# A change to a kernel

A Trainium2 kernel in raw Bass. Each change is traced through the code before it is run; then its result is given, and at the end why.

## The inputs

From the reference program:

~~~python
D_MODEL = 2048
BATCH = 1
SEQ = 256
DEPTH = 1
N_MIXERS = 4
Q_BLOCK = 128
EPS = 1e-6
FOX_HEADS = 16
FOX_HEAD_DIM = D_MODEL // FOX_HEADS
LRU_WIDTH = 2688
LRU_BLOCKS = 16
LRU_BLOCK_DIM = LRU_WIDTH // LRU_BLOCKS
CONV_WIDTH = 4
LRU_C = 8.0
SB_HEADS = 16
SB_HEAD_DIM = D_MODEL // SB_HEADS
MLSTM_HEADS = 4
MLSTM_QK_DIM = D_MODEL // 2 // MLSTM_HEADS
MLSTM_V_DIM = D_MODEL // MLSTM_HEADS
MLSTM_CHUNK = 64
MLSTM_M_INIT = -1e30
D_FF = 4 * D_MODEL
N_ATT_HEADS = 8
HEAD_DIM = 128
ATT_WIDTH = N_ATT_HEADS * HEAD_DIM
MOBA_BLOCK = 256
MOBA_TOPK = 3
Q_CHUNK = 128
N_SGU_GROUPS = 8
SGU_GROUP_DIM = 128
SGU_WIDTH = N_SGU_GROUPS * SGU_GROUP_DIM
SGU_CHUNK = 128
IN_SPLITS = (ATT_WIDTH, ATT_WIDTH, ATT_WIDTH, ATT_WIDTH,
             SGU_WIDTH, SGU_WIDTH, SGU_WIDTH,
             D_MODEL, D_MODEL)
IN_WIDTH = 4 * ATT_WIDTH + 3 * SGU_WIDTH + 2 * D_MODEL
NEG_INF = -1e30
_drawn_inputs = setup_inputs
def setup_inputs(seed=0):
    out = dict(first_inputs(seed))
    for name, value in second_inputs(seed + 1).items():
        if name != "x":
            out[name + "_2"] = value
    return out
def setup_inputs(seed=0):
    import zlib
    import numpy as np
    out = dict(_drawn_inputs(seed))
    spreads = {}
    factors = {'norm_g_2': 8.0,
     'q_norm_g_2': 25.024,
     'k_norm_g_2': 26.042,
     'sgu_norm_g_2': 27.012,
     'b_spatial_2': 4.703}
    for name, (base, spread) in spreads.items():
        noise = np.random.default_rng([zlib.crc32(name.encode()), seed]).standard_normal(out[name].shape)
        drawn = base * np.exp(spread * noise) if base else spread * noise
        out[name] = __import__('jax').numpy.asarray(drawn.astype(out[name].dtype))
    for name, factor in factors.items():
        out[name] = (out[name] * factor).astype(out[name].dtype)
    return out
~~~

## The kernel

This version passes the check below. Parts that the changes do not touch are left out, as marked.

~~~python
import collections
from contextlib import ExitStack
import concourse.bass as bass
from concourse import mybir
ALU = mybir.AluOpType
ACT = mybir.ActivationFunctionType
AX = mybir.AxisListType
F32 = mybir.dt.float32
F32R = mybir.dt.float32r
P = 128
TOK = 256
NT = TOK // P
D = 2048
KT = D // P
FOX_HEADS = 16
MOBA_HEADS = 8
FF_GROUPS = 4
CHUNK = 1024
RING = 4
TILE_CHUNKS = 2
GROUP_CHUNKS = 8
GROUP_COLS = 512
WIDE_CHUNKS = 16
PAIR_ORDER = (0, 1, 4, 2, 5, 3, 6, 7)
SEVEN_PAIRS = (4, 5, 6)
SEVEN_AT = (4, 8, 12)
# ... lines 27 to 32 stand in the diff
GELU_CUBE = 0.044715
GELU_SCALE = 0.7978845608028654
CLOCK_STEPS = 19
TURNED_BLOCKS = [(0, 1), (1, 2), (2, 4), (4, 6), (6, 8), (8, 10), (10, 12), (12, 16)]
# ... lines 37 to 39 left out
Forms = collections.namedtuple("Forms", "w_raw w_hi w_lo x_raw x_hi x_lo part")
FIRST = {}
for _name, _n in PHASES:
    FIRST[_name] = sum(n for m, n in PHASES[:len(FIRST)])
# ... lines 44 to 47 left out
GROUPS_BEFORE = {"fox_v": 0, "fox_out": 4, "mlp_head": 8, "mlp": 10, "qkv": 19, "gates": 24, "proj_b": 32,
# ... lines 49 to 61 left out
def build(nc, stream, x, x_turned, fox_w_f, fox_b_f, norm_rows, norm_cols, w_spatial, b_spatial, head_cols, out):
    fox_scratch = nc.dram_tensor("cum_rows", (FOX_HEADS, TOK), F32, kind="Internal").ap()
    with ExitStack() as ctx:
        def sb(name, shape, dt=F32):
            return ctx.enter_context(nc.sbuf_tensor(name, shape, dt))
        def sem(name):
            return ctx.enter_context(nc.semaphore(name))
# ... lines 69 to 71 left out
        res = sb("res", [P, NT, D])
        h_both = sb("h_both", [P, KT, 2 * TOK], F32R)
        a_base = nc.sbuf_base
        a_both = sb("a_both", [P, KT, 2 * TOK], F32R)
        h_hi, a_hi = [both[:, :, 0:TOK] for both in (h_both, a_both)]
        h_lo, a_lo = [both[:, :, TOK:2 * TOK] for both in (h_both, a_both)]
# ... lines 78 to 115 left out
        group_sum = wide[:, 0:NT * D].rearrange("p (t n) -> p t n", t=NT)
# ... lines 117 to 133 left out
        gate_flat = gate[:, :, :].rearrange("p t n -> p (t n)")
# ... lines 135 to 143 left out
        scaled = nc.alloc_sbuf_tensor_at("scaled", [P, 3, GROUP_COLS], F32, offset=bias_base)
        addend = [scaled[:, n, :] for n in range(3)] + [gate_flat[:, 7680:8192]]
# ... lines 146 to 148 left out
            return nc.alloc_sbuf_tensor_at(name, [P, *shape], dt, offset=a_base + 4 * at)
        h_part = [gate_flat[:, 2048 + n * 512:2560 + n * 512] for n in range(4)]
        h_raw = [h_part[q + 1].rearrange("p (f t) -> p f t", f=4) for q in range(STEPS)]
        h_sum = [gate_flat[:, 2048 + b * 256:2304 + b * 256] for b in range(2)]
# ... lines 153 to 158 stand in the diff
        u_gelu = gate_flat[:, 2048:4096].rearrange("p (g t) -> p g t", g=8)
        w_s = gate_flat[:, 4096:5120].rearrange("p (g t) -> p g t", g=8)
        b_s = gate_flat[:, 5120:6144].rearrange("p (g t) -> p g t", g=8)
        gelu_a = gate_flat[:, 6144:7168].rearrange("p (t n) -> p t n", t=NT)
        gelu_b = gate_flat[:, 7168:8192].rearrange("p (t n) -> p t n", t=NT)
        head_h = gate_flat[:, 1024:3072].rearrange("p (t n) -> p t n", t=NT)
        uz_a = [gate_flat[:, 6144 + b * 256:6400 + b * 256] for b in range(2)]
        uz_b = [gate_flat[:, 6656 + b * 256:6912 + b * 256] for b in range(2)]
        uz_x = [gate_flat[:, 7680 + b * 256:7936 + b * 256] for b in range(2)]
        mixed = gate_flat[:, 7168:7424]
        vb_head = [gate_flat[:, 7424:7680].rearrange("p (t n) -> p t n", t=NT), v_head]
        za_silu = rowg[:, :].rearrange("p (g t) -> p g t", g=8)
        bank = [ctx.enter_context(nc.psum_tensor(f"bank{n}", [P, 512], F32)) for n in range(8)]
        tile_sum = bank[0:2]
        group_bank = [bank[2:4], bank[4:6]]
        gate_bank = [bank[2:4], bank[0:2]]
# ... lines 175 to 180 stand in the diff
        turned = bank[7]
        mix_bank = bank[6:8]
        def turn_bank(s):
            return bank[(6, 7, 0, 1)[s % 4]]
# ... lines 185 to 189 left out
        def norm_gain(norm, kt):
# ... lines 191 to 196 left out
        chunk_done = sem("chunk_done")
        half_group_done = sem("half_group_done")
        tile_taken = [sem("tile_taken0"), sem("tile_taken1")]
        group_taken = [sem("group_taken0"), sem("group_taken1")]
# ... lines 201 to 271 left out
        form_hi_ready = sem("form_hi_ready")
        form_lo_ready = sem("form_lo_ready")
        forms_done = sem("forms_done")
        x_form_step = sem("x_form_step")
        x_form_hi_ready = sem("x_form_hi_ready")
        x_form_ready = sem("x_form_ready")
        join_step = sem("join_step")
        addend_ready = sem("addend_ready")
        added = [[sem(f"added{t}{n}") for n in range(2)] for t in range(NT)]
# ... lines 281 to 318 left out
        gate_taken = [sem("gate_taken0"), sem("gate_taken1")]
# ... lines 320 to 322 left out
        merged_hi = sem("merged_hi")
        merged_ready = sem("merged_ready")
        out_ready = sem("out_ready")
        stored = sem("stored")
        block = ctx.enter_context(nc.Block())
        @block.sync
        def _(sp):
# ... lines 330 to 334 left out
            def load_res(n):
                block_cols = slice(n * GROUP_COLS, (n + 1) * GROUP_COLS)
                sp.dma_start(res[:, :, block_cols], x_rows[:, :, block_cols]).then_inc(res_in[n], 16)
            def load_turned(n):
# ... lines 339 to 341 left out
                sp.dma_start(gate_flat[:, here], x_turned[:, there]).then_inc(x_feat_in[n], 16)
            def load_half(c, half):
                half_cols = slice(half * GROUP_COLS, (half + 1) * GROUP_COLS)
                sp.dma_start(raw[:, c, half_cols], stream[c, :, half_cols]).then_inc(first_landed[2 * c + half], 16)
# ... lines 346 to 356 left out
            for j in range(1, 4):
                for slot in range(RING):
                    sp.wait_ge(lo_ready, j * RING + (slot + 1 - RING))
                    load(j * RING + slot, slot)
                    if (j, slot) in ((1, 0), (1, 1)):
                        load_turned(6 + slot)
                    if (j * RING + slot) in (6, 8, 10, 12):
                        load_res((j * RING + slot - 6) // 2)
            with sp.Fori(4, N_CHUNKS // RING) as j:
# ... lines 366 to 376 stand in the diff
            def feature_tile(c, slot, taken, b):
                pe.wait_ge(tile_taken[b], taken + 1)
                for half in range(TILE_CHUNKS):
                    pe.wait_ge(hi_ready, c + (half + 1))
# ... lines 381 to 383 left out
                for half in range(TILE_CHUNKS):
                    pe.wait_ge(lo_ready, c + (half + 1))
                    for k in range(8):
                        mm = pe.matmul(tile_sum[b][:, 0:TOK], w_lo[:, slot + half, k * P:(k + 1) * P],
                                       h_both[:, 8 * half + k, 0:TOK], start=False, stop=half == 1 and k == 7)
                    mm.then_inc(chunk_done, 1)
            def group_chunk(c, slot, j, dst, x_hi, x_lo, chunks=GROUP_CHUNKS, k0=0):
                pe.wait_ge(lo_ready, c + 1)
                last = j == chunks - 1
# ... lines 393 to 395 left out
                for k, t in steps:
                    w = slice(k * GROUP_COLS, (k + 1) * GROUP_COLS)
                    tt = slice(t * P, (t + 1) * P)
                    parts = ((x_hi, w_hi), (x_lo, w_hi), (x_hi, w_lo))
                    for n, (xt, wt) in enumerate(parts):
                        mm = pe.matmul(dst[t][:, :], xt[:, k0 + 2 * j + k, tt], wt[:, slot, w],
                                       start=j == 0 and k == 0 and n == 0, stop=last and k == 1 and n == 2)
                    if last and k == 1 and t == 0:
                        mm.then_inc(half_group_done, 1)
                mm.then_inc(chunk_done, 1)
            def half_chunk(c, slot, j, dst, x_hi, x_lo, t, between={}):
                pe.wait_ge(lo_ready, c + 1)
                tt = slice(t * P, (t + 1) * P)
                for k in range(2):
# ... lines 410 to 412 left out
                    parts = ((x_hi, w_hi), (x_lo, w_hi), (x_hi, w_lo))
                    for n, (xt, wt) in enumerate(parts):
                        mm = pe.matmul(dst[t][:, :], xt[:, 2 * j + k, tt], wt[:, slot, w],
                                       start=j == 0 and k == 0 and n == 0,
                                       stop=j == GROUP_CHUNKS - 1 and k == 1 and n == 2)
                if t == 1:
                    mm.then_inc(chunk_done, 1)
                elif j == GROUP_CHUNKS - 1:
                    mm.then_inc(half_group_done, 1)
# ... lines 422 to 429 left out
            def group_pair(c, taken, x_hi, x_lo, before={}, after={}):
                group(c, 0, taken, x_hi, x_lo, before, after)
                group(c + GROUP_CHUNKS, 1, taken, x_hi, x_lo)
# ... lines 433 to 435 left out
            def opening_chunk(j):
                def products(k, xt, wt, first=False):
                    w = slice(k * GROUP_COLS, (k + 1) * GROUP_COLS)
                    for t in range(NT):
                        mm = pe.matmul(group_bank[0][t][:, :], xt[:, 2 * j + k, t * P:(t + 1) * P], wt[:, j % RING, w],
# ... lines 441 to 564 left out
            for k in range(KT):
                mm = pe.matmul(turned[:, :], f_cols[:, k, :], h_both[:, k, :], start=k == 0, stop=k == KT - 1)
            mm.then_inc(f_done, 1)
            def rows_of_rstd(norm):
                pe.wait_ge(diag_ready, norm)
                for t in range(NT):
                    mm = pe.matmul(score[:, t * P:(t + 1) * P], ones[:, :], rstd_diag[:, t, :],
                                   start=True, stop=True)
                mm.then_inc(rows_done, 1)
            def turn_gates():
                pe.wait_ge(f_rows_ready, 2)
                for t in range(NT):
                    mm = pe.matmul(turned[:, 256 + 16 * t:272 + 16 * t], f_rows[:, t * P:(t + 1) * P], f_fold,
# ... lines 578 to 610 left out
            group_pair(FIRST["fox_out"], 2, a_hi, a_lo, before={j: heads_in(j) for j in range(8)},
                       after={1: tail((turn_probs, 14), (scores, 15)), 3: tail((weigh_values, 14)),
# ... lines 613 to 615 left out
            def turn_head(g):
# ... lines 617 to 619 left out
                for b in range(2):
                    for q in range(2):
                        for t in range(NT):
                            f0 = g * GROUP_COLS + (2 * b + q) * P
                            mm = pe.transpose(bank[6 + b][:, q * TOK + t * P:q * TOK + (t + 1) * P],
                                              head_h[:, t, f0:f0 + P], ident[:, :])
                    mm.then_inc(head_turned, 1)
# ... lines 627 to 632 left out
            def hidden_in(g, kt):
                if g == 0 and kt < HEAD_TILES:
                    pe.wait_ge(head_ready, kt + 1)
                else:
                    pe.wait_ge(ff_ready, g * 16 + kt - 7)
            def cols_of(n):
                return slice(n * GROUP_COLS, (n + 1) * GROUP_COLS)
            def product(dst, x_parts, w_parts, start=False, stop=False):
                pe.matmul(dst[:, :], x_parts[0], w_parts[0], start=start, stop=False)
                pe.matmul(dst[:, :], x_parts[1], w_parts[0], start=False, stop=False)
# ... lines 643 to 649 stand in the diff
                    for n in range(2):
                        if first and 2 * t + n in bank_free:
# ... lines 652 to 657 stand in the diff
            def seven_products(c, j, q, w, plain, seven, x, forms, x_formed):
                kt = 2 * SEVEN_PAIRS[q]
                slot = j % RING
                first, last = q == 0, q == STEPS - 1
                def x_block(k, t):
                    return [part[:, kt + k, t * P:(t + 1) * P] for part in x]
                def x_form(f):
                    return [part[:, q, f, :] for part in (forms.x_hi, forms.x_lo)]
                def w_form(f):
                    return [part[:, f, :] for part in (forms.w_hi, forms.w_lo)]
                pe.wait_ge(lo_ready, c + j + 1)
                product(seven[0], x_block(0, 0), w_block(slot, 0), first, last)
                pe.wait_ge(x_form_ready, x_formed + q + 1)
                product(seven[1], x_form(0), w_block(slot, 1), first, last).then_inc(chunk_done, 1)
                pe.wait_ge(lo_ready, c + j + 2)
                product(plain[0], x_block(1, 0), w_block(slot + 1, 0))
                product(plain[1], x_form(3), w_block(slot + 1, 1)).then_inc(chunk_done, 1)
                pe.wait_ge(form_lo_ready, STEPS * w + q + 1)
                product(seven[3], x_form(2), w_form(1), first, last)
                product(seven[2], x_form(1), w_form(0), first, last)
                product(plain[2], x_block(1, 1), w_form(2)).then_inc(forms_done, 1)
            def joined(w):
                pe.wait_ge(join_step, 8 * w + 2)
            def fifth_read(w):
                return lambda: pe.wait_ge(join_step, 8 * w + 4)
            def wide_group(g, n):
                c = FIRST["mlp"] + g * 64 + 32 + 16 * n
                w = 2 * g + n
                plain, seven = plain_bank[n], seven_bank[n]
# ... lines 687 to 690 left out
                for j in range(0, WIDE_CHUNKS, 2):
                    pair = PAIR_ORDER[j // 2]
                    if n == 0:
                        hidden_in(g, 2 * pair + 1)
                    if j in SEVEN_AT:
                        if w:
                            pe.wait_ge(join_step, 8 * w)
                        else:
                            for b in range(2):
                                pe.wait_ge(group_taken[b], 6)
# ... lines 701 to 706 left out
            def qkv_group(i):
                c = FIRST["qkv"] + 16 + 16 * i
                w = WIDE_GROUPS + i
                plain, seven = h_bank[i % 2], h_seven[i % 2]
# ... lines 711 to 714 left out
                for j in range(0, WIDE_CHUNKS, 2):
                    pair = PAIR_ORDER[j // 2]
# ... lines 717 to 751 left out
            with pe.Fori(0, 4) as i:
                for b in range(2):
                    pe.wait_ge(w_s_ready, 1)
                    pe.wait_ge(vb_head_ready, i * 2 + (b + 1))
                    for t in range(NT):
                        mm = pe.matmul(mix_bank[b][:, t * P:(t + 1) * P], vb_head[b][:, t, :], one(w_s, i * 2 + b),
# ... lines 758 to 765 left out
            def gate_head(h, b, taken, first):
                c = FIRST["gates"] + h * 8
                n = h + FOX_HEADS
                pe.wait_ge(gate_taken[b], taken)
                for j in range(GROUP_CHUNKS):
                    group_chunk(c + j, j % RING, j, gate_bank[b], h_hi, h_lo)
                    if j == 1:
# ... lines 773 to 775 left out
                        for q in range(4):
                            mm = pe.transpose(turned[:, q * P:(q + 1) * P], qk_norm[:, q, :], ident[:, :])
                        mm.then_inc(qk_turned, 1)
# ... lines 779 to 781 left out
            pe.wait_ge(join_step, 8 * (WIDE_GROUPS + QKV_WIDE))
# ... lines 783 to 789 left out
            def turn_merged(n):
                pe.wait_ge(merged_f, 2 * n + 2)
                if n >= 1:
                    pe.wait_ge(merged_ready, 4 * n)
                for b in range(2):
                    for q in range(2):
                        for t in range(NT):
                            f0 = (2 * b + q) * P
                            mm = pe.transpose(bank[6 + b][:, q * TOK + t * P:q * TOK + (t + 1) * P],
                                              merged[n % 2][:, t, f0:f0 + P], ident[:, :])
                    mm.then_inc(merged_turned, 1)
            def project(name, n, taken, k0, after={}):
                pe.wait_ge(gate_taken[n % 2], taken)
                for j in range(4):
                    group_chunk(FIRST[name] + 4 * n + j, j, j, gate_bank[n % 2], a_hi, a_lo, 4, k0)
                    if j in after:
                        after[j]()
            pe.wait_ge(sgu_ready, 8)
            for n in range(4):
                project("proj_b", n, 5 + n // 2, 8,
                        {1: lambda: weigh_values(FOX_HEADS + MOBA_HEADS - 1)} if n == 0 else {})
# ... lines 811 to 822 stand in the diff
                act.wait_ge(chunk_done, c + 1)
                act.wait_ge(raw_landed[slot], lap * 16 + 16)
                nc.scalar.activation(w_hi[:, slot, :], raw[:, slot, :], ACT.Copy).then_inc(hi_ready, 1)
            def splits(c, lap, slots):
                for s in slots:
                    split(c + s, s, lap)
# ... lines 829 to 835 left out
            def norm_half(norm, s, k):
                kt = 2 * (norm_step(s)[1] if norm else s) + k
                nc.scalar.activation(h_hi[:, kt, step_tokens(norm, s)], norm_source(norm, s, k), ACT.Copy,
                                     scale=norm_gain(norm, kt)).then_inc(xt_hi, 1)
# ... lines 840 to 845 left out
            def keep_probT(n):
                act.wait_ge(t_done, n + 1)
                nc.scalar.activation(probT[:, :], turned[:, 0:384], ACT.Copy).then_inc(probT_ready, 1)
            def fox_att_hi(n):
                act.wait_ge(pv_done, n + 1)
                nc.scalar.activation(one(a_hi, n), pv_sum[:, 0:TOK], ACT.Copy).then_inc(att_hi, 1)
            act.dma_start(raw[:, 0, 0:GROUP_COLS], stream[0, :, 0:GROUP_COLS]).then_inc(first_landed[0], 16)
# ... lines 853 to 945 left out
            def next_split(k):
                split(k, k % RING, k // RING + 1)
# ... lines 948 to 1000 left out
            def head_to_hi(g):
                for b in range(2):
                    act.wait_ge(head_turned, 2 * g + b + 1)
                    for q in range(2):
                        nc.scalar.activation(a_hi[:, 4 * g + 2 * b + q, :], bank[6 + b][:, q * TOK:(q + 1) * TOK],
                                             ACT.Copy).then_inc(head_hi, 1)
# ... lines 1007 to 1014 left out
            def mlp_tiles(g, i):
                c = FIRST["mlp"] + g * 64
                lap = g * 16 + (FIRST["mlp"] // RING + 1)
                for b in range(2):
# ... lines 1019 to 1022 left out
                    nc.scalar.activation(one(a_hi, i * 2 + b), relu2[b], ACT.Copy).then_inc(ff_hi, 1)
# ... lines 1024 to 1026 left out
                    if b == 1 and isinstance(i, int) and i in SEVEN_PAIRS:
                        q = SEVEN_PAIRS.index(i)
                        act.wait_ge(x_form_step, 4 * (STEPS * g + q) + 4)
                        if g:
                            act.wait_ge(forms_done, 2 * STEPS * g)
                        nc.scalar.activation(x_form_hi[:, q, :, :], x_form_raw, ACT.Copy).then_inc(x_form_hi_ready, 1)
            def wide_form(w, q, forms):
                step = STEPS * w + q
                act.wait_ge(form_step, 4 * step + 4)
                if step:
                    act.wait_ge(forms_done, step)
                nc.scalar.activation(forms.w_hi[:, :, :], forms.w_raw, ACT.Copy).then_inc(form_hi_ready, 1)
            def wide_split(c, w, j, forms, seven):
                ahead = j + RING
                if ahead in SEVEN_AT:
                    act.wait_ge(form_step, 4 * (STEPS * w + SEVEN_AT.index(ahead)) + 2)
                next_split(c + j)
# ... lines 1044 to 1053 stand in the diff
                for j in range(WIDE_CHUNKS):
                    wide_split(c, w, j, mlp_forms, seven_bank[n])
                    if n == 1 and j < 2:
                        scale_addends(w - 1, j)
            def scale_addends(w, t):
                for n in range(2):
                    block = 2 * t + n
                    act.wait_ge(join_step, 8 * w + block + 5)
                    nc.scalar.activation(addend[block], addend[block], ACT.Copy,
# ... lines 1063 to 1065 left out
            def ff_square(n, t):
                number = square_number(n, t)
                if n < 2:
                    act.wait_ge(added[t][n], 16 * WIDE_GROUPS)
# ... lines 1070 to 1089 left out
            for j in range(7):
                next_split(c + 48 + j)
                if j < 2:
                    scale_addends(WIDE_GROUPS - 1, j)
# ... lines 1094 to 1096 left out
            for t in range(NT):
                ff_square(2, t)
            next_split(c + 55)
            for j in range(4):
# ... lines 1101 to 1108 stand in the diff
                next_split(c + 4 + m)
                res_square(2, 2 * m)
                res_square(2, 2 * m + 1)
            for m in range(4):
                next_split(c + 8 + m)
                if m >= 2:
                    h_forms_hi(m - 2)
            h_forms_hi(2)
# ... lines 1117 to 1121 left out
            for n in range(2):
                act.wait_ge(rstd_ready, 3)
                for t in range(NT):
                    m = 2 * n + t
                    cols_n = slice(n * GROUP_COLS, (n + 1) * GROUP_COLS)
# ... lines 1127 to 1133 left out
                act.sem_inc(group_taken[n], 1)
# ... lines 1135 to 1148 left out
            def qkv_squares(i, block, half):
                t, n = divmod(block, 2)
                if half == 0:
                    act.wait_ge(join_step, 8 * (WIDE_GROUPS + i) + block + 5)
# ... lines 1153 to 1167 left out
            def qkv_part(i, at):
                block, piece = divmod(at, 3)
# ... lines 1170 to 1187 left out
            with act.Fori(0, 4) as i:
                for b in range(2):
                    g = i * 2 + b
                    c, lap = uz_chunks(0, i, b)
# ... lines 1192 to 1197 left out
            with act.Fori(0, 4) as i:
                for b in range(2):
                    g = i * 2 + b
                    c, lap = uz_chunks(1, i, b)
# ... lines 1202 to 1207 left out
            with act.Fori(0, 4) as i:
                for b in range(2):
                    g = i * 2 + b
                    c, lap = uz_chunks(2, i, b)
# ... lines 1212 to 1215 left out
            def moba_att_hi(n):
                act.wait_ge(att_f_ready, n - 15)
                nc.scalar.activation(one(a_hi, n - FOX_HEADS), att_f[:, :], ACT.Copy).then_inc(att_hi, 1)
            def gate_head(h, b, first):
                n = h + FOX_HEADS
                c = FIRST["gates"] + h * 8
                lap = h * 2 + (FIRST["gates"] // RING + 1)
# ... lines 1223 to 1237 left out
                act.sem_inc(gate_taken[b], 1)
# ... lines 1239 to 1246 left out
            def merged_to_hi(n):
                for b in range(2):
                    act.wait_ge(merged_turned, 2 * n + b + 1)
                    for q in range(2):
                        nc.scalar.activation(h_hi[:, 4 * n + 2 * b + q, :], bank[6 + b][:, q * TOK:(q + 1) * TOK],
                                             ACT.Copy, scale=0.5).then_inc(merged_hi, 1)
            c = FIRST["proj_b"]
            for k in range(16):
                next_split(c + k)
                if k == 1:
                    moba_att_hi(FOX_HEADS + MOBA_HEADS - 1)
            c = FIRST["proj_a"]
            for k in range(16):
                next_split(c + k)
# ... lines 1261 to 1270 stand in the diff
                dve.wait_ge(hi_ready, c + (RING + 1))
                nc.vector.tensor_tensor(w_lo[:, slot, :], raw[:, slot, :], w_hi[:, slot, :].bitcast(F32),
                                        ALU.subtract).then_inc(lo_ready, 1)
            def rests(c, slots):
                for s in slots:
                    rest(c + s, s)
# ... lines 1277 to 1281 left out
            def norm_half(norm, s, k):
                kt = 2 * (norm_step(s)[1] if norm else s) + k
# ... lines 1284 to 1287 left out
            def soften(n, add):
                dve.wait_ge(s_done, n + 1)
                nc.vector.tensor_tensor(logit[:, :], score[:, 0:384], add[:, :], ALU.add).then_inc(logit_ready, 1)
# ... lines 1291 to 1310 left out
            for s in (*tile_taken, *group_taken, *gate_taken):
                dve.sem_inc(s, 1)
# ... lines 1313 to 1327 left out
            def keep_v(n):
                g = n % 2
                dve.wait_ge(chunk_done, FIRST["fox_v"] + 8 * (n + 1))
                cols_n = slice(n * GROUP_COLS, (n + 1) * GROUP_COLS)
# ... lines 1332 to 1565 left out
            def outer_sums(step, c, slot, forms):
                for s in range(2):
                    dve.wait_ge(raw_landed[slot + s], 16 * (c // RING) + 16)
                if step:
                    dve.wait_ge(form_lo_ready, step)
                b11, b12, b21, b22 = w_blocks(slot)
                nc.vector.tensor_tensor(forms.w_raw[:, 1, :], b22, b12, ALU.subtract).then_inc(form_step, 1)
                nc.vector.tensor_tensor(b12, b12, b11, ALU.subtract).then_inc(form_step, 1)
            def inner_sum(step, slot, forms):
                b11, diff, b21, b22 = w_blocks(slot)
                dve.wait_ge(form_step, 4 * step + 2)
                nc.vector.tensor_tensor(forms.w_raw[:, 0, :], b22, diff, ALU.subtract).then_inc(form_step, 1)
            def last_sum(step, slot, forms):
                b11, diff, b21, b22 = w_blocks(slot)
                dve.wait_ge(form_step, 4 * step + 3)
                nc.vector.tensor_tensor(forms.w_raw[:, 2, :], b21, forms.w_raw[:, 0, :],
                                        ALU.subtract).then_inc(form_step, 1)
            def form_rest(step, forms):
                dve.wait_ge(form_hi_ready, (STEPS + 1) * (step // STEPS) + step % STEPS + 1)
                nc.vector.tensor_tensor(forms.w_lo[:, :, :], forms.w_raw, forms.w_hi[:, :, :].bitcast(F32),
                                        ALU.subtract).then_inc(form_lo_ready, 1)
# ... lines 1587 to 1600 left out
            def join_seven(w, seven, part):
                p5, p6, p7 = [seven[k][:, :] for k in range(1, 4)]
                mlp_again = 0 < w < WIDE_GROUPS
                dve.wait_ge(form_hi_ready, (STEPS + 1) * w + STEPS + 1)
                if mlp_again:
                    dve.wait_ge(added[0][1], 16 * w)
                nc.vector.tensor_tensor(part[1], part[0], p6, ALU.add).then_inc(join_step, 1)
                if mlp_again:
                    dve.wait_ge(added[1][0], 16 * w)
                dve.wait_ge(join_step, 8 * w + 1)
                nc.vector.tensor_tensor(part[2], part[1], p7, ALU.add).then_inc(join_step, 1)
                dve.wait_ge(join_step, 8 * w + 2)
                nc.vector.tensor_tensor(part[1], part[1], p5, ALU.add).then_inc(join_step, 1)
                if mlp_again:
                    dve.wait_ge(added[1][1], 16 * w)
                nc.vector.tensor_tensor(part[3], part[2], p5, ALU.add).then_inc(join_step, 1)
            def wide_step(c, w, q, forms, drain=None):
                at = SEVEN_AT[q]
                step = STEPS * w + q
                outer_sums(step, c + at, at % RING, forms)
                if drain:
                    drain(0, 0)
                inner_sum(step, at % RING, forms)
                if drain:
                    drain(0, 1)
                last_sum(step, at % RING, forms)
                if drain:
                    drain(1, 0)
                    drain(1, 1)
                for k in range(2):
                    rest(c + at - RING + k, (at + k) % RING)
                form_rest(step, forms)
                for k in range(2, 4):
                    rest(c + at - RING + k, (at + k) % RING)
# ... lines 1635 to 1661 left out
            def ff_gain(n, t):
                cols_n = slice(n * GROUP_COLS, (n + 1) * GROUP_COLS)
# ... lines 1664 to 1666 left out
            def ff_drain(t):
                add_half(FF_GROUPS - 1, 3, 1, t)
                if t == 1:
                    dve.wait_ge(ff_sum_ready, 4)
                    dve.sem_inc(group_taken[1], 1)
# ... lines 1672 to 1701 left out
            rests(c + 52, range(RING - 1))
# ... lines 1703 to 1707 left out
            rest(c + 55, 3)
            rest(c + 56, 0)
            for t in range(NT):
                ff_gain(2, t)
# ... lines 1712 to 1719 stand in the diff
                    kt = 2 * SEVEN_PAIRS[q] + b
                    nc.vector.tensor_tensor(h_sum[b], h_hi[:, kt, :].bitcast(F32), h_lo[:, kt, :].bitcast(F32),
                                            ALU.add).then_inc(x_form_step, 1)
                a11, a21 = [h_sum[0][:, t * P:(t + 1) * P] for t in range(NT)]
                a12, a22 = [h_sum[1][:, t * P:(t + 1) * P] for t in range(NT)]
                s1, s2, s3, s4 = [qkv_forms.x_raw[q][:, f, :] for f in range(4)]
                dve.wait_ge(x_form_step, done + 2)
                nc.vector.tensor_tensor(s1, a21, a22, ALU.add).then_inc(x_form_step, 1)
                nc.vector.tensor_tensor(s3, a11, a21, ALU.subtract).then_inc(x_form_step, 1)
                dve.wait_ge(x_form_step, done + 3)
# ... lines 1730 to 1737 stand in the diff
            dve.wait_ge(chunk_done, c)
            next_rest(c + 8)
            scale_of_rows(2)
            h_forms(0)
            next_rest(c + 9)
            h_forms(1)
            next_rest(c + 10)
            diagonal(3)
            h_forms(2)
# ... lines 1747 to 1750 left out
            for n in range(2):
                cols_n = slice(n * GROUP_COLS, (n + 1) * GROUP_COLS)
                for t in range(NT):
                    m = 2 * n + t
                    dve.wait_ge(vb_sq1, m + 1)
                    nc.vector.tensor_scalar(gelu_b[:, t, :], gelu_a[:, t, :], GELU_CUBE, 1.0, ALU.mult,
                                            ALU.add).then_inc(vb_step, 1)
# ... lines 1758 to 1775 left out
                for t in range(NT):
                    m = 2 * n + t
                    dve.wait_ge(vb_sq2, m + 1)
                    nc.vector.tensor_reduce(vb_sq[:, t, 4 * n:4 * n + 4],
                                            gelu_a[:, t, :].rearrange("p (h d) -> p h d", h=4), AX.X,
                                            ALU.add).then_inc(vb_sums, 1)
# ... lines 1782 to 1893 left out
            for n in range(4):
# ... lines 1895 to 1900 left out
                cols_n = slice(n * GROUP_COLS, (n + 1) * GROUP_COLS)
# ... lines 1902 to 1908 left out
                dve.sem_inc(gate_taken[n % 2], 1)
            def merged_to_lo(n):
                for b in range(2):
                    dve.wait_ge(merged_hi, 4 * n + 2 * b + 2)
                    for q in range(2):
                        kt = 4 * n + 2 * b + q
                        nc.vector.scalar_tensor_tensor(out=h_lo[:, kt, :], in0=bank[6 + b][:, q * TOK:(q + 1) * TOK],
                                                       scalar=0.5, in1=h_hi[:, kt, :].bitcast(F32), op0=ALU.mult,
                                                       op1=ALU.subtract).then_inc(merged_ready, 1)
            c = FIRST["proj_a"]
            for n in range(4):
# ... lines 1920 to 1923 left out
                cols_n = slice(n * GROUP_COLS, (n + 1) * GROUP_COLS)
                if n >= 2:
                    dve.wait_ge(merged_turned, 2 * n - 2)
                for t in range(NT):
                    nc.vector.scalar_tensor_tensor(out=merged[n % 2][:, t, :], in0=gate[:, t, cols_n], scalar=1.0,
                                                   in1=gate_bank[n % 2][t][:, :], op0=ALU.add,
                                                   op1=ALU.mult).then_inc(merge_ready, 1)
                dve.wait_ge(merge_ready, 2 * n + 10)
                dve.sem_inc(gate_taken[n % 2], 1)
                for t in range(NT):
# ... lines 1934 to 1955 stand in the diff
            nc.gpsimd.memset(ident[:, :], 0.0).then_inc(consts_made, 1)
            pool.wait_ge(consts_made, 2)
            nc.gpsimd.affine_select(out=ident[:, :], in_=ident[:, :], compare_op=ALU.not_equal, fill=1.0, base=0,
                                    pattern=[[-1, P]], channel_multiplier=1).then_inc(consts_made, 1)
            nc.gpsimd.memset(ones[:, :], 1.0).then_inc(consts_made, 1)
            nc.gpsimd.memset(f_zero.bitcast(F32), 0.0).then_inc(f_zeroed, 1)
            def pow_norm(dst, n, var, ready):
                nc.gpsimd.tensor_scalar(mean_sq[:, :], sq_all[:, :], 1.0 / D, EPS, ALU.mult,
                                        ALU.add).then_inc(var, 1)
# ... lines 1965 to 1993 left out
            def stage_fox(h, first):
# ... lines 1995 to 1998 left out
                nc.gpsimd.tensor_tensor(bias[:, 0:P], rows[:, 0:P], c0.broadcast_to([P, P]),
                                        ALU.add).then_inc(bias_step, 1)
# ... lines 2001 to 2092 left out
def token_groups(w):
    k, f = w.shape
    return w.reshape(k // 256, 2, P, f // GROUP_COLS, GROUP_COLS).transpose(3, 0, 2, 1, 4).reshape(-1, P, CHUNK)
def wide_groups(w):
    order = [2 * p + k for p in PAIR_ORDER for k in range(2)]
    return w.reshape(KT, P, -1, CHUNK).transpose(2, 0, 1, 3)[:, order].reshape(-1, P, CHUNK)
# ... lines 2099 to 2101 left out
def kernel(**inputs):
# ... lines 2103 to 2107 left out
    w1, w2, w2nd = a["mlp_w1"][0], a["mlp_w2"][0], a["w_in_2"][0]
# ... lines 2109 to 2111 left out
    parts = [
        token_groups(fox[:, 2 * D:3 * D]),
        np.stack([fox_q, fox_k], axis=1).reshape(-1, P, CHUNK),
        token_groups(a["fox_w_out"][0]),
    ]
    for g in range(FF_GROUPS):
        head = HEAD_TILES * P if g == 0 else 0
        if head:
            parts += [paired_groups(w1[:, 0:head])]
        parts += [feature_tiles(w1[:, g * D + head:(g + 1) * D])]
        n_wide = min(2, WIDE_GROUPS - 2 * g)
        parts += [wide_groups(w2[g * D:(g + 1) * D, 0:n_wide * CHUNK])]
        if n_wide < 2:
# ... lines 2125 to 2131 stand in the diff
        "x": a["x"],
        "x_turned": np.ascontiguousarray(np.concatenate(
            [by_feature(a["norm_g"][0, 0]),
             a["x"][0].T.reshape(KT, P, TOK).transpose(1, 0, 2).reshape(P, KT * TOK)], axis=1)),
# ... lines 2136 to 2152 left out
~~~

## The check

Each version is built for the chip and then run in the instruction-level simulator with its race detector on. The run must end, and the outputs must be finite and agree with the reference within bounds. A version can fail by a data race, a semaphore race, a deadlock, NaN or inf, wrong values, a read of memory that it has not written, or a refusal by the build. The simulator fills memory that was never written with NaN and refuses most reads of bytes that still belong to an earlier tile. The race detector takes semaphore waits and drains, with what follows from them, as order. Queue order serves between TensorE's matmuls and transposes, except in the row-tile case below; on another engine it does not order a compute instruction's write after an earlier compute instruction's read, whatever the distance. It also counts as data races, when nothing orders them, two engines on one PSUM bank and 32-partition quadrant, reads included; two matmuls from different row tiles of one tiling mode into one bank and quadrant; and two Pool instructions in which different Q7 cores both read or both write the same 16 partitions, the cores being counted from each operand's start partition. A wait on an engine's compute instruction covers its earlier compute instructions. Most reads of SBUF or PSUM bytes last written under another tensor's name are refused, padding included.

## Change 1, to the kernel above

~~~diff
--- before.py
+++ after.py
@@ -27,6 +27,7 @@
 STEPS = len(SEVEN_AT)
 WIDE_GROUPS = 7
 QKV_WIDE = 3
+OUT_WIDE = 2
 EPS = 1e-6
 SCALE = float(P) ** -0.5
 NEG = -1e30
@@ -153,6 +154,7 @@
         qkv_forms = Forms(in_a("h_w_raw", 0, [3, GROUP_COLS], F32)[:, :, :], in_a("h_w_hi", 1536, [3, GROUP_COLS]),
                           in_a("h_w_lo", 3072, [3, GROUP_COLS]), h_raw,
                           in_a("h_x_hi", 4608, [STEPS, 4, P]), in_a("h_x_lo", 6144, [STEPS, 4, P]), h_part)
+        out_forms = qkv_forms._replace(w_raw=gate_flat[:, 6144:7680].rearrange("p (f n) -> p f n", f=3))
         hidden = [gate_flat[:, b * 256:(b + 1) * 256] for b in range(2)]
         relu2 = [gate_flat[:, 512 + b * 256:768 + b * 256] for b in range(2)]
         vb = gate_flat[:, 0:2048].rearrange("p (t n) -> p t n", t=NT)
@@ -175,6 +177,8 @@
         plain_bank = [[bank[6], bank[7], bank[0], bank[1]], bank[2:6]]
         seven_bank = [[bank[2], bank[5], bank[3], bank[4]], plain_bank[0]]
         h_bank = [[bank[2], bank[3], bank[7], bank[6]], [bank[0], bank[1], bank[5], bank[4]]]
+        out_bank = [bank[2:6], [bank[0], bank[6], bank[7], bank[1]]]
+        out_seven = [[bank[0], bank[1], bank[6], bank[7]], [bank[2], bank[5], bank[3], bank[4]]]
         h_seven = [[bank[0], bank[4], bank[1], bank[5]], [bank[2], bank[6], bank[3], bank[7]]]
         pv_sum = bank[4]
         score = bank[6]
@@ -366,11 +370,13 @@
                 for slot in range(RING):
                     sp.wait_ge(lo_ready, j * RING + (slot + 1 - RING))
                     load(j * RING + slot, slot)
-            for n in range(4):
-                for t in range(NT):
-                    sp.wait_ge(out_ready, n * NT + t + 1)
-                    cols_n = slice(n * GROUP_COLS, (n + 1) * GROUP_COLS)
-                    sp.dma_start(out[0, t * P:(t + 1) * P, cols_n], group_sum[:, t, cols_n]).then_inc(stored, 16)
+            for i in range(OUT_WIDE):
+                for t in range(NT):
+                    for k in range(2):
+                        n = 2 * i + k
+                        sp.wait_ge(out_ready, 4 * i + 2 * t + k + 1)
+                        cols_n = slice(n * GROUP_COLS, (n + 1) * GROUP_COLS)
+                        sp.dma_start(out[0, t * P:(t + 1) * P, cols_n], group_sum[:, t, cols_n]).then_inc(stored, 16)
             sp.wait_ge(stored, 16 * 4 * NT)
         @block.tensor
         def _(pe):
@@ -643,7 +649,7 @@
                 return pe.matmul(dst[:, :], x_parts[0], w_parts[1], start=False, stop=stop)
             def w_block(slot, n):
                 return [part[:, slot, cols_of(n)] for part in (w_hi, w_lo)]
-            def wide_chunk(c, j, kt, plain, x, bank_free={}):
+            def wide_chunk(c, j, kt, plain, x, bank_free={}, final=False):
                 first, last = j == 0, j == WIDE_CHUNKS - 1
                 pe.wait_ge(lo_ready, c + j + 1)
                 for t in range(NT):
@@ -652,6 +658,8 @@
                             bank_free[2 * t + n]()
                         x_block = [part[:, kt, t * P:(t + 1) * P] for part in x]
                         mm = product(plain[2 * t + n], x_block, w_block(j % RING, n), first, last)
+                        if last and final and (t, n) == (1, 0):
+                            mm.then_inc(half_group_done, 1)
                     if last and t == 0:
                         mm.then_inc(half_group_done, 1)
                 mm.then_inc(chunk_done, 1)
@@ -811,12 +819,33 @@
             pe.wait_ge(att_ready, FOX_HEADS + MOBA_HEADS)
             for n in range(4):
                 project("proj_a", n, 7 + n // 2, 0, {2: lambda m=n - 1: turn_merged(m)} if n else {})
-            def merged_in(j):
-                return lambda: pe.wait_ge(merged_ready, 2 * j + 2)
-            pe.wait_ge(gate_taken[0], 9)
-            group_pair(FIRST["out"], 7, h_hi, h_lo, before={j: merged_in(j) for j in range(8)},
-                       after={2: lambda: turn_merged(3)})
-            group_pair(FIRST["out"] + 16, 8, h_hi, h_lo)
+            def out_group(i):
+                c = FIRST["out"] + 16 * i
+                w = WIDE_GROUPS + QKV_WIDE + i
+                if i:
+                    joined(w - 1)
+                else:
+                    pe.wait_ge(gate_taken[0], 9)
+                for j in range(0, WIDE_CHUNKS, 2):
+                    pair = PAIR_ORDER[j // 2]
+                    if i == 0:
+                        pe.wait_ge(merged_ready, 2 * pair + 2)
+                    if j in SEVEN_AT:
+                        if i:
+                            pe.wait_ge(out_ready, 4)
+                        else:
+                            pe.wait_ge(gate_taken[1], 9)
+                            pe.wait_ge(merged_ready, 16)
+                        seven_products(c, j, SEVEN_AT.index(j), w, out_bank[i], out_seven[i], (h_hi, h_lo), out_forms,
+                                       STEPS * (FF_GROUPS + 1))
+                        continue
+                    for k in range(2):
+                        wide_chunk(c, j + k, 2 * pair + k, out_bank[i], (h_hi, h_lo),
+                                   {3: fifth_read(w - 1)} if i else {}, i == OUT_WIDE - 1)
+                        if i == 0 and j + k == 2:
+                            turn_merged(3)
+            for i in range(OUT_WIDE):
+                out_group(i)
         @block.scalar
         def _(act):
             def split(c, slot, lap):
@@ -1044,10 +1073,14 @@
                 if ahead - 1 in SEVEN_AT:
                     wide_form(w, SEVEN_AT.index(ahead - 1), forms)
                 if j == SEVEN_AT[-1] + 1:
-                    act.wait_ge(forms_done, STEPS * w + STEPS)
-                    if 0 < w < WIDE_GROUPS:
-                        act.wait_ge(added[0][0], 16 * w)
-                    nc.scalar.activation(forms.part[0], seven[0][:, :], ACT.Copy).then_inc(form_hi_ready, 1)
+                    first_part(w, forms, seven)
+            def first_part(w, forms, seven):
+                act.wait_ge(forms_done, STEPS * w + STEPS)
+                if 0 < w < WIDE_GROUPS:
+                    act.wait_ge(added[0][0], 16 * w)
+                if w == WIDE_GROUPS + QKV_WIDE + 1:
+                    act.wait_ge(out_ready, 4)
+                nc.scalar.activation(forms.part[0], seven[0][:, :], ACT.Copy).then_inc(form_hi_ready, 1)
             def wide_splits(g, n):
                 c = FIRST["mlp"] + g * 64 + 32 + 16 * n
                 w = 2 * g + n
@@ -1101,8 +1134,8 @@
                 next_split(c + 56 + j)
             boundary(2, FIRST["qkv"] - 8, lambda t: ff_square(3, t))
             c = FIRST["qkv"]
-            def h_forms_hi(q):
-                act.wait_ge(x_form_step, 4 * STEPS * FF_GROUPS + 6 * q + 6)
+            def h_forms_hi(q, lap=0):
+                act.wait_ge(x_form_step, 4 * STEPS * FF_GROUPS + 6 * (STEPS * lap + q) + 6)
                 nc.scalar.activation(qkv_forms.x_hi[:, q, :, :], qkv_forms.x_raw[q], ACT.Copy).then_inc(x_form_hi_ready, 1)
             for m in range(4):
                 norm_block(2, 8 + m)
@@ -1261,10 +1294,20 @@
                 if k >= 4 and k % 4 == 2:
                     merged_to_hi(k // 4 - 1)
             c = FIRST["out"]
-            for k in range(32 - RING):
-                next_split(c + k)
-                if k == 2:
-                    merged_to_hi(3)
+            w = WIDE_GROUPS + QKV_WIDE
+            h_forms_hi(0, 1)
+            wide_split(c, w, 0, out_forms, out_seven[0])
+            h_forms_hi(1, 1)
+            wide_split(c, w, 1, out_forms, out_seven[0])
+            wide_split(c, w, 2, out_forms, out_seven[0])
+            merged_to_hi(3)
+            wide_split(c, w, 3, out_forms, out_seven[0])
+            h_forms_hi(2, 1)
+            for j in range(4, WIDE_CHUNKS):
+                wide_split(c, w, j, out_forms, out_seven[0])
+            for j in range(WIDE_CHUNKS - RING):
+                wide_split(c + 16, w + 1, j, out_forms, out_seven[1])
+            first_part(w + 1, out_forms, out_seven[1])
         @block.vector
         def _(dve):
             def rest(c, slot):
@@ -1712,8 +1755,10 @@
             rests(c + 56, range(1, RING))
             boundary(2, FIRST["qkv"] - 8, ff_drain, ff_total, lambda t: ff_gain(3, t))
             c = FIRST["qkv"]
-            def h_forms(q):
-                done = 4 * STEPS * FF_GROUPS + 6 * q
+            def h_forms(q, lap=0):
+                done = 4 * STEPS * FF_GROUPS + 6 * (STEPS * lap + q)
+                if lap:
+                    dve.wait_ge(merged_ready, 2 * SEVEN_PAIRS[q] + 2)
                 if q:
                     dve.wait_ge(x_form_step, done)
                 for b in range(2):
@@ -1730,8 +1775,8 @@
                 nc.vector.tensor_tensor(s2, s1, a11, ALU.subtract).then_inc(x_form_step, 1)
                 dve.wait_ge(x_form_step, done + 5)
                 nc.vector.tensor_tensor(s4, a12, s2, ALU.subtract).then_inc(x_form_step, 1)
-            def h_forms_lo(q):
-                dve.wait_ge(x_form_hi_ready, STEPS * FF_GROUPS + q + 1)
+            def h_forms_lo(q, lap=0):
+                dve.wait_ge(x_form_hi_ready, STEPS * (FF_GROUPS + lap) + q + 1)
                 nc.vector.tensor_tensor(qkv_forms.x_lo[:, q, :, :], qkv_forms.x_raw[q],
                                         qkv_forms.x_hi[:, q, :, :].bitcast(F32),
                                         ALU.subtract).then_inc(x_form_ready, 1)
@@ -1934,22 +1979,64 @@
                     nc.vector.tensor_tensor(merged[n % 2][:, t, :], merged[n % 2][:, t, :], merge_b[:, t, cols_n],
                                             ALU.add).then_inc(merged_f, 1)
             c = FIRST["out"]
-            for n in range(4):
-                cols_n = slice(n * GROUP_COLS, (n + 1) * GROUP_COLS)
-                for j in range(8):
-                    if 8 * n + j < 32 - RING:
-                        rest(c + 8 * n + j, j % RING)
-                    if n == 0 and j == 2:
-                        merged_to_lo(3)
-                for t in range(NT):
-                    if t == 0:
-                        dve.wait_ge(half_group_done, GROUPS_BEFORE["out"] + n + 1)
-                    else:
-                        dve.wait_ge(chunk_done, c + 8 * n + 8)
-                    nc.vector.tensor_tensor(group_sum[:, t, cols_n], group_bank[n % 2][t][:, :],
-                                            res[:, t, cols_n], ALU.add).then_inc(out_ready, 1)
-                dve.wait_ge(out_ready, 2 * n + 2)
-                dve.sem_inc(group_taken[n % 2], 1)
+            w = WIDE_GROUPS + QKV_WIDE
+            def out_block(i, t, n):
+                start = i * 1024 + n * GROUP_COLS
+                return slice(start, start + GROUP_COLS)
+            def add_rows(i):
+                dve.wait_ge(join_step, 8 * (w + i) + 4)
+                for block in range(4):
+                    t, n = divmod(block, 2)
+                    nc.vector.tensor_tensor(h_part[block], h_part[block], res[:, t, out_block(i, t, n)],
+                                            ALU.add).then_inc(join_step, 1)
+            def out_drain(i, t, n):
+                block = 2 * t + n
+                if t == 0:
+                    dve.wait_ge(half_group_done, GROUPS_BEFORE["out"] + i + 1)
+                elif i == 1 and n == 0:
+                    dve.wait_ge(half_group_done, GROUPS_BEFORE["out"] + 3)
+                else:
+                    dve.wait_ge(chunk_done, c + 16 * i + WIDE_CHUNKS)
+                dve.wait_ge(join_step, 8 * (w + i) + block + 5)
+                nc.vector.tensor_tensor(group_sum[:, t, out_block(i, t, n)], h_part[block], out_bank[i][block][:, :],
+                                        ALU.add).then_inc(out_ready, 1)
+            step = STEPS * w
+            h_forms(0, 1)
+            outer_sums(step, c + 4, 0, out_forms)
+            inner_sum(step, 0, out_forms)
+            last_sum(step, 0, out_forms)
+            h_forms(1, 1)
+            rest(c, 0)
+            rest(c + 1, 1)
+            form_rest(step, out_forms)
+            h_forms_lo(0, 1)
+            h_forms_lo(1, 1)
+            rest(c + 2, 2)
+            merged_to_lo(3)
+            rest(c + 3, 3)
+            h_forms(2, 1)
+            wide_step(c, w, 1, out_forms)
+            h_forms_lo(2, 1)
+            wide_step(c, w, 2, out_forms)
+            rests(c + 12, range(2))
+            join_seven(w, out_seven[0], h_part)
+            rests(c + 12, range(2, RING))
+            add_rows(0)
+            for q in range(STEPS):
+                if q < STEPS - 1:
+                    wide_step(c + 16, w + 1, q, out_forms, (lambda t, n: out_drain(0, t, n)) if q == 0 else None)
+                else:
+                    outer_sums(step + 5, c + 28, 0, out_forms)
+                    inner_sum(step + 5, 0, out_forms)
+                    last_sum(step + 5, 0, out_forms)
+                    rests(c + 24, range(2))
+                    form_rest(step + 5, out_forms)
+                    rests(c + 24, range(2, RING))
+            join_seven(w + 1, out_seven[1], h_part)
+            add_rows(1)
+            for t in range(NT):
+                for n in range(2):
+                    out_drain(1, t, n)
         @block.gpsimd
         def _(pool):
             nc.gpsimd.memset(half_neg[:, :], -0.5).then_inc(consts_made, 1)
@@ -2125,7 +2212,8 @@
             parts += [token_groups(w2[g * D:(g + 1) * D, n_wide * CHUNK:])]
     parts += [paired_groups(v_b)] + [wide_groups(m) for m in (q, k, v)]
     parts += [feature_tiles(m) for m in (u_b, z_b, z_a)]
-    parts += [token_groups(m) for m in (w2nd[:, 7168:], a["w_proj_b_2"][0], a["w_proj_a_2"][0], a["w_out_2"][0])]
+    parts += [token_groups(m) for m in (w2nd[:, 7168:], a["w_proj_b_2"][0], a["w_proj_a_2"][0])]
+    parts += [wide_groups(a["w_out_2"][0])]
     by_feature = lambda g: g.reshape(KT, P).T
     arrays = {
         "stream": np.concatenate(parts, axis=0),
~~~

### Trace

1. Hunks in order.
- `OUT_WIDE = 2`.
- `out_forms`: `qkv_forms` with `w_raw` at `gate_flat[:, 6144:7680]`.
- `out_bank` = [2,3,4,5], [0,6,7,1]; `out_seven` = [0,1,6,7], [2,5,3,4].
- SP: stores of `out` ordered by i, t, k, on `out_ready`.
- `wide_chunk`: a `final` flag adds a `half_group_done`.
- PE: `out_group` replaces two `group_pair` calls and their `group_taken` waits.
- ACT: `first_part` is split out; `h_forms_hi` gets a lap; the out loop uses `wide_split`.
- DVE: `h_forms` and `h_forms_lo` get a lap; the out loop uses seven-product steps, `add_rows`, `out_drain`.
- Host: `w_out_2` goes through `wide_groups`.

2. Does the weight order match? `PAIR_ORDER[2], [4], [6]` are 4, 5, 6, which are `SEVEN_PAIRS`, met at j = 4, 8, 12. The chunk count is 32 as before (two groups of 16). Stores: `4*i + 2*t + k + 1` runs 1..8, the order of `out_ready`, and n = 2i+k gives column 512n, equal to `i * 1024 + n * GROUP_COLS`. Eight stores make 128, as the last wait asks.

3. Step constants. w = 10 and 11, so steps run 30..35. Qkv ends at w = 9, step 29, so `form_step` is 120, `form_lo_ready` 30 and `form_hi_ready` 40. Step 30 waits for 122, 123 and 124 on `form_step` and 41 on `form_hi_ready`. `x_form_step` stands at 48+18 = 66; `h_forms(0, 1)` makes six increments and ACT waits for 72. `x_form_hi_ready` stands at 12+3 = 15 and `h_forms_lo(0, 1)` waits for 16. PE's `x_formed` is `STEPS * (FF_GROUPS + 1)` = 15, so it waits for 16. All agree. `join_step` stands at 80, which PE already waits for before the gates.

4. Group 0 banks. Chunk 0 writes banks 2..5 after `gate_taken[0]` >= 9, which is proj_a n = 2 drained. Banks 4 and 5 were also the old second group's banks; their last reader is in left-out lines, with `att_ready` waited for earlier. Banks 0, 1, 6, 7 at j = 4: `gate_taken[1]` >= 9 is n = 3 drained (n = 3 itself waited for 8), and `merged_ready` >= 16 follows DVE's read of banks 6 and 7, itself behind `merged_hi`. Closed.

5. Can the start deadlock? PE runs c..c+2, then `turn_merged(3)`, then c+3 (pair 1, `merged_ready` 4). DVE: `h_forms(0,1)` needs `merged_ready` 10, from `merged_to_lo(2)`. `outer_sums(30, c+4)` needs raw chunks c+4 and c+5, loaded once `lo_ready` is c+1 and c+2; `rest(k)` makes chunk k+4, so c+4 is already reached. `rest(c)` and `rest(c+1)` need ACT's splits after chunks c and c+1. The split at j = 0 waits for `form_step` 122, given. `form_rest` needs ACT's `wide_form` at j = 1. `rest(c+2)` follows split 2, and `merged_to_lo(3)` follows `merged_to_hi(3)`, placed after split 2. Only then is `merged_ready` 16, which PE meets at j = 4. No circle.

6. Does `h_forms(0,1)` overwrite bytes still read? It writes `gate_flat` 2048..3072; `w_raw` takes 6144..7680. These are gate columns 2048..3583 of each token tile; where `merge_b` lies is left out. If it is that half of `gate`, n = 3's late reads are at 3584..4096 and 7680..8192. `x_raw[2]` is at 3584..4096, and `h_forms(2,1)` waits for `merged_ready` 14, made by `merged_to_lo(3)` after those merges. 7680.. is not written. The waits for 10 and 12 are met by `merged_to_lo(2)`, which comes after the merges of n = 0..2. So even that layout is ordered.

7. The `in_a` buffers share memory with `a_both`. `x_hi` begins at float 4608, k-tile 9; proj_a reads k-tiles 0..7, and proj_b, which reads 8..15, has drained before `merged_ready` 10. `w_hi` (1536..3072) overlaps proj_a's operand: `wide_form` comes after `next_split(c + 1)`, which waits for `chunk_done` c+2, past proj_a. `w_lo` follows `form_hi_ready`. Each is written under its own name, `x_hi` and `x_lo` slice by slice, before PE reads that part.

8. Middle. `wide_step(c, w, 1)` needs raw c+8 and c+9, hence `lo_ready` c+5 and c+6: `rest(c)` and `rest(c+1)` done. PE at j = 8 needs `x_form_ready` 17, done; at j = 12 it needs 18, from `h_forms_lo(2,1)` before the second `wide_step`. Step 32's inputs c+12, c+13 follow rests c+4 and c+5.

9. `first_part(10)` at j = 13 waits for `forms_done` 33 and writes `h_part[0]` from bank 0. DVE's last read of `h_sum` in that range lies before `x_form_ready` 18, which PE passed. `join_seven(10)` writes `h_part[1..3]`, the old `x_raw`, after `form_hi_ready` 44, behind the same chain, so the write-after-read on DVE has a semaphore path. It reads banks 6, 7, 1 while PE writes 2..5.

10. Group 1 banks. PE waits for `join_step` 82: bank 0 (ACT, before the join), bank 6 (81), bank 7 (82) are read. Block 3 is bank 1, p5, read last at 84, and `{3: fifth_read(w - 1)}` waits for 84. At j = 4 the sevens take banks 2..5 after `out_ready` 4. DVE's drains need `half_group_done` +1 and `chunk_done` c+16, both from group 0, so no circle; chunks c+16..c+19 were split to low parts before `add_rows(0)`.

11. Does group 1 reuse `h_part` too soon? `out_drain(0)` reads it on DVE, and ACT's `first_part(11)` has `act.wait_ge(out_ready, 4)`; `join_seven(11)` waits for `form_hi_ready` 48, behind it. `add_rows` waits for `join_step` +4, each drain for block+5. ACT's twelve splits end at chunk c+31, forms arise at j = 1, 5, 9, and the explicit `first_part` replaces the j = 13 one. DVE's unrolled q = 2 equals `wide_step` (c+28, rests c+24..c+27).

12. Last drains. Group 0 gives one `half_group_done`, group 1 gives +2 after t = 0 and +3 on (1,0). Reads of banks 0 and 6 happen while PE writes 7 and 1; bank 7 after +3 while PE writes 1; bank 1 after `chunk_done` c+32. `mm` at (1,0) has only that increment. The join reads banks 5, 3, 4 and ACT bank 2, none of which PE then writes.

13. Values: block 0 is plain + part 0, as `join_seven` defines for qkv, with `res` added in `add_rows`. The operands are SBUF or PSUM on DVE and ACT, with one PSUM input each, within the limit of one PSUM tensor input that the Trainium skill gives for VectorE (PSUM — Partial Sum Buffer). The removed `group_taken` increments had only the removed waits after them in the printed code.

14. Weighing: no fault was found. The riskiest access is DVE and ACT reusing `h_part` in group 1, closed by `act.wait_ge(out_ready, 4)`; next is the reuse of `gate_flat`, whose other users are partly left out. The forecast is a pass.

Verdict before the run: it passes the check (chance of passing: 84 in 100).

### Result

The version passed the check. It also gave the right result on a Trainium2 chip.

## Why change 1 passed

A near version failed with a data race:

~~~text
RaceCondition: Single-core race (core 0)
READ(h_both) without proper synchronization with prior op WRITE(h_both) which is DVE instruction #1672, but this READ is only synchronized with DVE instructions through #1665.
Prior Instruction I-13192 : DVE TensorScalarPtr wait:S[merged_hi]>=14 out=[dt.float32r@h_both_set+6400:[[8192, 128], [1, 256]]] in=[dt.float32@bank6_set:[[512, 128], [1, 256]], 0.5, dt.float32@h_both_set+6144:[[8192, 128], [1, 256]]] op0=AluOpType.mult reverse0=False op1=AluOpType.subtract reverse1=False apply_transpose=False is_tensor_scalar_addr=False is_scalar_tensor_tensor=True is_tensor_tensor_scan=False negate_second_output=False  update:S[merged_ready]++1
[cut]
~~~

From that version to this one:

~~~diff
--- before.py
+++ after.py
@@ -1758,4 +1758,6 @@
             def h_forms(q, lap=0):
                 done = 4 * STEPS * FF_GROUPS + 6 * (STEPS * lap + q)
+                if lap:
+                    dve.wait_ge(merged_ready, 2 * SEVEN_PAIRS[q] + 2)
                 if q:
                     dve.wait_ge(x_form_step, done)
~~~

The easiest break is a VectorE read after a VectorE write in `h_both`. `merged_to_lo(3)` writes `h_lo` for k-tiles 12 to 15. One `rest` later, `h_forms(2, 1)` reads k-tiles 12 and 13, since `SEVEN_PAIRS[2]` is 6. PE's wait for `merged_ready` 16 does not order this DVE read, and the `x_form_step` wait in `h_forms` covers DVE's compute instructions only up to the last form step of `h_forms(1, 1)`, which comes before `merged_to_lo(3)`.

The line that closes it is `dve.wait_ge(merged_ready, 2 * SEVEN_PAIRS[q] + 2)`. For q = 2 it waits for 14, and the writes of k-tiles 12 and 13 are increments 13 and 14. For q = 0 and 1 it waits for 10 and 12, which cover tiles 8, 9 and 10, 11.

The near version lacks only that wait. Its message names a DVE write with `merged_hi` >= 14 at offset 6400, which is 12 * 512 + 256: `h_lo[:, 12, :]`. The reader is cut off; it is likely the `h_sum` addition of `h_forms(2, 1)`, which was ordered after DVE instructions only through #1665.

The rule is the checker's, as the message shows. The Trainium skill's VectorE page agrees: the DRAIN does not make a same-engine read-after-write safe. In the earlier lap 0 call the wait is skipped; what orders `h_lo` there stands in left-out lines.

The trace in hindsight. The forecast was right, but the deciding access was never tested. Steps 5 and 6 used the `merged_ready` waits of `h_forms` only for progress and for the reuse of `gate_flat`, never for the read of `h_lo` just written by DVE. Step 14 named another access as riskiest.

Step 6 is false in "These are gate columns 2048..3583 of each token tile": taking `gate` as two tiles of 4096 columns, `h_forms(0,1)` covers columns 2048..3071 of tile 0, and `w_raw` 2048..3583 of tile 1.

Steps 4 and 6 rested in part on left-out lines (old readers of banks 4 and 5, the place of `merge_b`); the pass settles both for the checker.

To carry over. When a VectorE helper is called again on operands that VectorE itself has just written, check that a semaphore wait that covers those writes, or an explicit drain, comes before the read, since queue order and the DRAIN after each op do not make the read safe.
